# A change to a kernel

A Trainium2 kernel in raw Bass. Each change is traced through the code before it is run; then its result is given, and at the end why.

## The inputs

From the reference program:

~~~python
D_MODEL = 1024
BATCH = 1
SEQ = 1024
DEPTH = 2
DEC_BATCH = 8
DEC_SEQ = 1
PAST_LEN = 8192
PAGE_SIZE = 128
N_MIXERS = 2
N_DN_LAYERS = (DEPTH + 1) // 2
N_S5_LAYERS = DEPTH // 2
DN_QK_HEADS = 8
DN_V_HEADS = 16
DN_HEAD_K = 128
DN_HEAD_V = 128
DN_KEY_DIM = DN_QK_HEADS * DN_HEAD_K
DN_VAL_DIM = DN_V_HEADS * DN_HEAD_V
DN_CONV_DIM = 2 * DN_KEY_DIM + DN_VAL_DIM
DN_CONV_W = 4
DN_CHUNK = 64
DN_IN_DIM = DN_CONV_DIM + DN_VAL_DIM + 2 * DN_V_HEADS
S5_GROUP = 16
S5_GROUPS = D_MODEL // S5_GROUP
S5_STATE = 64
FFN_HIDDEN = -(-(8 * D_MODEL) // (3 * 256)) * 256
EPS = 1e-6
kernel_name = 'hybrid_gdn_s5_decoder_step'
~~~

The reference program's inputs, by name, type and shape:

~~~text
x_prompt: float32 [1, 1024, 1024]
x_sample: float32 [8, 1, 1024]
state_dn_ssm: float32 [1, 8, 16, 128, 128]
state_dn_conv: float32 [1, 8, 3, 4096]
state_s5_re: float32 [1, 8, 64, 64]
state_s5_im: float32 [1, 8, 64, 64]
norm_mix_g: float32 [2, 1024]
norm_ffn_g: float32 [2, 1024]
final_norm_g: float32 [1024]
w_dn_in: float32 [1, 1024, 6176]
dn_conv_w: float32 [1, 4, 4096]
dn_a_log: float32 [1, 16]
dn_dt_bias: float32 [1, 16]
dn_norm_g: float32 [1, 128]
w_dn_out: float32 [1, 2048, 1024]
s5_a_re: float32 [1, 64, 64]
s5_a_im: float32 [1, 64, 64]
s5_log_dt: float32 [1, 64]
s5_b_re: float32 [1, 64, 64, 16]
s5_b_im: float32 [1, 64, 64, 16]
s5_c_re: float32 [1, 64, 16, 64]
s5_c_im: float32 [1, 64, 16, 64]
s5_d: float32 [1, 1024]
w_s5_glu: float32 [1, 1024, 2048]
w_ffn_in: float32 [2, 1024, 5632]
w_ffn_out: float32 [2, 2816, 1024]
~~~

## The kernel

This version passes the check below. Parts that the changes do not touch are left out, as marked.

~~~python
import math
from contextlib import ExitStack
import numpy as np
import concourse.bass as bass
from concourse import mybir
F32 = mybir.dt.float32
F32R = mybir.dt.float32r
ALU = mybir.AluOpType
AF = mybir.ActivationFunctionType
P = 128
D = 1024
KT = D // P
T = 1024
B = 8
N = T + B
NC3 = 3
NB = N // NC3
# ... lines 18 to 20 left out
FT = FF // P
UW = KT * P
# ... lines 23 to 29 left out
NPAIR = 32
PQ = 4
SR = NPAIR // PQ
XC = NBLK + 1 + B
UC = XC + B
NF = FT // 2
UNITS_MIX, UNITS_FFN, UNITS_GLU = 8, 6, 2
N_UNITS = 1 + HQK * UNITS_MIX + 2 * (FT // 2) * UNITS_FFN + KT * UNITS_GLU
def build(nc, dr, plan):
    ctx = ExitStack()
    with ctx:
        def sb(name, shape, dt=F32, c=ctx):
            return c.enter_context(nc.sbuf_tensor(name, shape, dt))
        def sem(name):
            return ctx.enter_context(nc.semaphore(name))
        x = sb("x", [P, KT, N])
        hhi = sb("hhi", [P, KT, N], F32R)
        hlo = sb("hlo", [P, KT, N], F32R)
        wtick = sb("wtick", [P, 2])
        wraw = sb("wraw", [P, 2, UW])
        whi = sb("whi", [P, 2, UW], F32R)
        wlo = sb("wlo", [P, 2, UW], F32R)
        ones = sb("ones", [P, P])
        ident = sb("ident", [P, P])
        gains = sb("gains", [P, 5, KT])
        ps = ctx.enter_context(nc.psum_tensor("ps", [P, 8, 512], F32))
        w_loaded = [sem("w_loaded0"), sem("w_loaded1")]
        w_hi = sem("w_hi")
        w_split = sem("w_split")
        lev_done = sem("lev_done")
        const_ready = sem("const_ready")
        in_x = sem("in_x")
        in_par = sem("in_par")
        in_conv = sem("in_conv")
        in_state = sem("in_state")
        out_conv = sem("out_conv")
        out_sp = sem("out_sp")
        out_state = sem("out_state")
        u_store = [sem(f"u_store{k}") for k in range(KT)]
        inner_in = [sem("inner_in0"), sem("inner_in1")]
        outer_in = [sem("outer_in0"), sem("outer_in1")]
        bc_in = sem("bc_in")
        ee_kept = sem("ee_kept")
        cp_kept = sem("cp_kept")
        wt_kept = sem("wt_kept")
        kk_kept = sem("kk_kept")
        y_store = sem("y_store")
        y_in = sem("y_in")
        s5_out = [sem("s5_out0"), sem("s5_out1")]
        out_y = sem("out_y")
        sems = {"PE": sem("pe_steps"), "ACT": sem("act_steps"), "DVE": sem("dve_steps"), "POOL": sem("pool_steps")}
        class Eng:
            def __init__(self, who, eng):
                self.who, self.e = who, eng
                self.n, self.seen, self.pfx, self.i = 0, {}, "", 0
            def begin(self, phase, i):
                self.i, self.pfx = i, f"{phase}{i}."
            def go(self, ins, *names):
                ins.then_inc(sems[self.who], 1)
                self.n += 1
                for name in names:
                    if name is not None:
                        plan[(self.who, self.pfx + name)] = self.n
                return ins
            def until(self, who, value):
                if value > self.seen.get(who, 0):
                    self.e.wait_ge(sems[who], value)
                    self.seen[who] = value
            def after(self, who, name):
                value = plan.get((who, self.pfx + name))
                if value is None:
                    plan["missing"].add((who, self.pfx + name))
                    value = 1
                self.until(who, value)
            def do(self, ins, *names):
                self.go(ins, *names)
                if self.who != "PE":
                    self.until(self.who, self.n)
# ... lines 108 to 110 left out
            def mark(self):
                self.do(nc.scalar.activation(eps_t[:, 1:2], eps_t[:, 0:1], AF.Copy), "marked")
            def end(self):
                plan[(self.who, self.pfx + "end")] = self.n
            def bank(self, name):
                b = plan.get(("bank", self.pfx + name))
                if b is None:
                    plan["missing"].add(("bank", self.pfx + name))
                    b = 0
                return b
            def meet(self):
                for who in sems:
                    value = plan.get((who, self.pfx + "end"), 0)
                    if value:
                        self.until(who, value)
        unit_base = {}
        ub = 0
        for ph, per, cnt in (("prolog", 1, 1), ("mix", UNITS_MIX, HQK), ("ffn0", UNITS_FFN, FT // 2),
                             ("glu", UNITS_GLU, KT), ("ffn1", UNITS_FFN, FT // 2)):
            unit_base[ph] = (ub, per)
            ub += per * cnt
        assert ub == N_UNITS
        def ffn_units(ph):
            b0 = unit_base[ph][0]
            out = []
            for f in range(NF + 1):
                if f < NF:
# ... lines 138 to 141 left out
        m0 = unit_base["mix"][0]
# ... lines 143 to 147 left out
        stream += [m0 + UNITS_MIX * (HQK - 1) + u for u in (6, 7)] + ffn_units("ffn0")
        stream += list(range(unit_base["glu"][0], unit_base["ffn1"][0])) + ffn_units("ffn1")
        place = {u: k for k, u in enumerate(stream)}
        glu0 = place[unit_base["glu"][0]]
        assert sorted(stream) == list(range(N_UNITS))
        def blk(n):
            return slice(n * NB, (n + 1) * NB)
        def unit(ph, i, u):
            base, per = unit_base[ph]
            return base + i * per + u
# ... lines 158 to 166 stand in the diff
                    w_h = whi[:, s, kt * P:(kt + 1) * P]
                    w_l = wlo[:, s, kt * P:(kt + 1) * P]
                    for w, r in ((w_h, hhi), (w_h, hlo), (w_l, hhi)):
                        ins = nc.tensor.matmul(out, w, r[:, kt, blk(n)], start=k == 0, stop=k == 3 * KT - 1)
# ... lines 171 to 176 stand in the diff
                m = 4 * half + mm
                for n in range(NC3):
                    out = ps[:, bank(m, n), 0:NB]
                    k = 0
                    for kt in range(2):
                        c = kt * 512 + mm * P
                        for w, r in ((whi, rhi), (whi, rlo), (wlo, rhi)):
                            ins = nc.tensor.matmul(out, w[:, s, c:c + P], r[:, kt, blk(n)], start=k == 0, stop=k == 5)
                            k += 1
                    p.go(ins, f"out{m}.{n}")
            plan[("PE", f"unit{u}")] = p.n
        def add_out(v):
            for m in range(KT):
                for n in range(NC3):
                    v.after("PE", f"out{m}.{n}")
                    v.do(nc.vector.tensor_tensor(x[:, m, blk(n)], ps[:, 3 * (m % 2) + n, 0:NB], x[:, m, blk(n)], ALU.add), f"x{m}.{n}")
        def norm_pe(p, banks=0):
            for kt in range(KT):
                p.after("ACT", f"sq{kt}")
                for n in range(NC3):
                    ins = nc.tensor.matmul(ps[:, banks + n, 0:NB], ones[:, :], nsq[:, kt % 2, blk(n)], start=kt == 0, stop=kt == KT - 1)
                p.do(ins, f"ss{kt}")
        LOGEXP = "natural_log_exp_and_others"
        def norm_act(a):
            nc.scalar.preload_act_table_set(LOGEXP)
            for kt in range(KT):
                if kt >= 2:
                    a.after("PE", f"ss{kt - 2}")
                a.do(nc.scalar.activation(nsq[:, kt % 2, :], x[:, kt, :], AF.Square), f"sq{kt}")
            a.after("PE", f"ss{KT - 1}")
# ... lines 207 to 225 stand in the diff
        sc = sb("sc", [P, 5, NPAIR])
        dskip = sb("dskip", [32, KT, PQ])
        R = lambda k: sc[:, kept[k]] if k in kept else tsc[:, k]
        mixc = ctx.enter_context(ExitStack())
        mix = {}
        def m_(name, shape):
            mix[name] = sb(name, shape, F32, mixc)
            return mix[name]
# ... lines 234 to 260 left out
        nsq = qkv[:, 0:2]
        nr = zb[:, 1]
        nh = qkv[:, 2:4]
        ba = zb[:, 0]
# ... lines 265 to 273 stand in the diff
                ins = nc.tensor.transpose(ps[:, 0, c * 32:(c + 1) * 32], ba[0:32, c * P:(c + 1) * P], ident[0:32, 0:32])
            ins = nc.tensor.transpose(ps[0:B, 1, 0:32], ba[0:32, T:N], ident[0:32, 0:32])
            p.do(ins, "bat")
            p.after("DVE", "g")
            nc.tensor.matmul(ps[:, 2, 0:128], upin[:, :], tabs[:, 1].rearrange("p c h -> p (c h)"), start=True, stop=True)
            nc.tensor.matmul(ps[:, 2, 128:256], slow[:, :], tabs[:, 1].rearrange("p c h -> p (c h)"), start=True, stop=True)
# ... lines 280 to 289 stand in the diff
            a.after("DVE", "z")
            a.e.wait_ge(in_par, 16 * 6)
            a.do(nc.scalar.activation(bst[:, 1, :], bst[:, 0, :], AF.Exp, scale=-1.0), "eb")
            a.do(nc.scalar.activation(bst[:, 3, :], bst[:, 3, :], AF.Exp, scale=-1.0), "ez")
            a.do(nc.scalar.activation(bst[:, 5, 0:HV], alog[:, 0, :], AF.Exp), "ea")
            a.do(nc.scalar.activation(R(0), par[:, 2], AF.Exp), "dt")
            a.do(nc.scalar.activation(bst[:, 3, :], bst[:, 3, :], AF.Ln, bias=1.0), "ln")
            a.after("PE", "cum")
            a.do(nc.scalar.activation(tabs[:, 2:5].rearrange("p t c h -> p (t c h)"), ps[:, 2, 0:384], AF.Exp), "tab")
            a.do(nc.scalar.activation(stab[:, 0].rearrange("p h b -> p (h b)"), ps[:, 3, 0:128], AF.Exp), "stab")
            a.after("DVE", "rth")
# ... lines 301 to 307 stand in the diff
            v.e.wait_ge(in_par, 16 * 6)
            for t in range(2):
                src = ps[:, 0, 0:256].rearrange("p (c f) -> p c f", f=32)[:, :, 16 * t:16 * t + 16]
                v.do(V.tensor_copy(bst[:, 2 * t, 0:nb_].rearrange("p (c h) -> p c h", h=HV), src))
# ... lines 312 to 321 left out
            v.after("ACT", "ln")
# ... lines 323 to 360 left out
        def mix_pe(p):
# ... lines 362 to 364 left out
            def use(b, who, name):
                if b in held:
                    p.after(*held[b])
                held[b] = (who, name)
                plan[("bank", p.pfx + name)] = b
                return b
            def take(who, name):
                nonlocal dense
                dense += 1
                return use(DENSE[(dense - 1) % 7], who, name)
# ... lines 375 to 378 left out
            def dense_steps(i, t):
                u = unit("mix", i, t)
                s = wait_weights(p, u)
                for n in range(NC3):
                    b = take("ACT", f"{i}.cv{t}.{n}" if t < 4 else f"{i}.z{t - 4}.{n}")
                    k = 0
                    for kt in range(KT):
                        w_h = whi[:, s, kt * P:(kt + 1) * P]
                        w_l = wlo[:, s, kt * P:(kt + 1) * P]
# ... lines 388 to 399 left out
                p.go(nc.tensor.matmul(ps[:, b, 0:2 * w], ones[:, :], gate_buf(w), start=True, stop=True), g + "ones")
# ... lines 401 to 468 left out
            def slot(i, q, s):
# ... lines 470 to 523 left out
                piece = piece_at(q, s)
# ... lines 525 to 590 left out
        def mix_act(a):
# ... lines 592 to 607 left out
            def root(i, j):
                g = f"{i}."
                for n in range(NC3):
                    a.after("PE", g + f"nk{j}.{n}")
                    a.go(A.activation(sqr[j][:, blk(n)], ps[:, a.bank(g + f"ln{j}.{n}"), 0:NB], AF.Ln, bias=eps_t[:, 0:1]), g + f"ln{j}.{n}")
                a.after("ACT", g + f"ln{j}.{NC3 - 1}")
                a.go(A.activation(sqr[j], sqr[j], AF.Exp, scale=-0.5), g + f"nr{j}")
# ... lines 615 to 644 left out
            def slot(i, q, s):
# ... lines 646 to 650 left out
                if s == 4 and q % 2:
                    k = 2 * i + q // 2 + 1
                    if k < 2 * HQK:
                        a.e.wait_ge(out_state, 16 * k)
                        A.dma_start(S0[:, :, :], dr["sin"][k // 2, :, B * (k % 2):B * (k % 2 + 1)]).then_inc(in_state, 16)
# ... lines 656 to 671 left out
                if h is not None and s == 11:
                    a.after("DVE", f"{i}.snew{h}.1")
                    A.dma_start(dr["sout"][i, :, B * h:B * (h + 1)], S0[:, :, :]).then_inc(out_state, 16)
            def state_out(i):
                a.after("DVE", f"{i}.{NQ - 1}.S{QCH - 1}")
                A.dma_start(dr["sp"][i], S[:, :, :]).then_inc(out_sp, 16)
            A.dma_start(cst[:, :, :, :], dr["cin"][0]).then_inc(in_conv, 16)
            A.dma_start(S0[:, :, :], dr["sin"][0, :, 0:B]).then_inc(in_state, 16)
            for i in range(HQK):
# ... lines 681 to 704 left out
                A.dma_start(dr["cso"][i], cso[:, :, :, :]).then_inc(out_conv, 16)
                A.dma_start(dr["cpo"][i], cpo[:, :, :]).then_inc(out_conv, 16)
                if i + 1 < HQK:
                    A.dma_start(cst[:, :, :, :], dr["cin"][i + 1]).then_inc(in_conv, 16)
# ... lines 709 to 743 left out
        def mix_dve(v):
# ... lines 745 to 859 left out
            def slot(i, q, s):
# ... lines 861 to 863 left out
                piece = piece_at(q, s - 1)
# ... lines 865 to 996 left out
        def rotation(p):
            held = [None] * 8
            turn = 0
            def take(who, name):
                nonlocal turn
                b = turn % 8
                if held[b] is not None:
                    p.after(*held[b])
                held[b] = (who, name)
                plan[("bank", p.pfx + name)] = b
                turn += 1
                return b
            return take
# ... lines 1010 to 1018 stand in the diff
                            project(p, unit(ph, f, 2 * j + 1), lambda n: take("DVE", f"ab{f}.{j}.{n}"), f"u{f}.{j}.")
# ... lines 1020 to 1042 stand in the diff
                    if f < NF:
                        if f >= 2:
                            a.after("PE", f"out{f - 2}.{KT - 1}.{NC3 - 1}")
                        for j in range(2):
                            for n in range(NC3):
                                a.after("PE", f"g{f}.{j}.{n}")
                                if f >= 1:
                                    a.after("DVE", f"ab{f - 1}.{j}.{n}")
                                a.go(nc.scalar.activation(sg[:, j, blk(n)], ps[:, a.bank(f"sg{f}.{j}.{n}"), 0:NB], AF.Silu), f"sg{f}.{j}.{n}")
                            if ph == "ffn0" and j == 0 and 0 <= f - 3 < SR:
                                table_act_drain(a, f - 3)
                            if ph == "ffn0" and j == 1 and f == 0:
                                a.after("DVE", "red")
                                a.go(nc.scalar.activation(tsc[:, 8:10].rearrange("p a b -> p (a b)"), tsc[:, 3:5].rearrange("p a b -> p (a b)"), AF.Sin), "trig")
                            for n in range(NC3):
                                a.after("DVE", f"ab{f}.{j}.{n}")
                                a.go(nc.scalar.activation(ahi[:, f % 2, j, blk(n)], ab[:, j, blk(n)], AF.Copy), f"ahi{f}.{j}.{n}")
# ... lines 1060 to 1069 stand in the diff
                for f in range(NF + 1):
                    if f < NF:
                        side = table_dve(v, f) if ph == "ffn0" else iter(())
                        share = 1400 if f == 0 else 7600 if f == 1 else 4300
                        def aside():
                            left = share
                            while left > 0:
                                left -= next(side, share)
                        for j in range(2):
                            for n in range(NC3):
                                v.after("PE", f"u{f}.{j}.{n}")
                                v.after("ACT", f"sg{f}.{j}.{n}")
                                v.go(V.tensor_tensor(ab[:, j, blk(n)], ps[:, v.bank(f"ab{f}.{j}.{n}"), 0:NB], sg[:, j, blk(n)], ALU.mult), f"ab{f}.{j}.{n}")
                                if n >= 1:
                                    low(f, j, n - 1)
                                if n < NC3 - 1:
                                    aside()
                            low(f, j, NC3 - 1)
                            if j == 0:
                                aside()
                        for _ in side:
# ... lines 1091 to 1100 stand in the diff
        ab = sb("ab", [P, 2, N])
        n_sq, n_r, n_h = sg, sb("n_r", [P, N]), ab
        rf = {"sg": sg, "ab": ab}
        lam = sb("lam", [P, 2, 9, NPAIR])
# ... lines 1105 to 1122 left out
        ahi = f_("ahi", [P, 2, 2, N], F32R)
        alo = f_("alo", [P, 2, 2, N], F32R)
# ... lines 1125 to 1152 left out
        keep_tab = nc.dram_tensor("keep_tab", (SR, P, TABW), F32, kind="Internal").ap()
        keep_ee = nc.dram_tensor("keep_ee", (SR, P, 2, PQ, NBLK), F32, kind="Internal").ap()
        keep_u = nc.dram_tensor("keep_u", (SR, P, STEP, UC), F32, kind="Internal").ap()
        keep_y = nc.dram_tensor("keep_y", (SR, P, STEP, XC), F32, kind="Internal").ap()
# ... lines 1157 to 1301 left out
        def table_act_start(a, f):
# ... lines 1303 to 1310 left out
            if 0 <= r < SR:
                if r:
                    a.after("DVE", f"bp{r - 1}")
                A.dma_start(bq[:, :, :, :], dr["b"][r]).then_inc(bc_in, 16)
                A.dma_start(cq[:, :, :, :], dr["c"][r]).then_inc(bc_in, 16)
# ... lines 1316 to 1330 left out
        def s5_sync(s):
            sp = s.e
            s.begin("s5", 0)
            def inputs(r):
# ... lines 1335 to 1339 left out
                sp.dma_start(tab[o][:, 0:TWT], keep_tab[r, :, 0:TWT]).then_inc(inner_in[o], 16)
                sp.wait_ge(u_store[r], 16)
                sp.dma_start(uu[r % 3][:, :, :], keep_u[r].rearrange("(g c) j n -> (c j) g n", c=G16)).then_inc(inner_in[o], 16)
            def tables(r):
# ... lines 1344 to 1348 left out
                sp.dma_start(tab[o][:, TWT:TABW], keep_tab[r, :, TWT:TABW]).then_inc(outer_in[o], 16)
                sp.dma_start(eel[o][:, :, :, :], keep_ee[r]).then_inc(outer_in[o], 16)
                sp.dma_start(xp[o][:, :, :, NBLK + 1:XC], dr["s5i"][r]).then_inc(outer_in[o], 16)
            def store_u(kt):
                s.after("DVE", f"hs{kt}")
                sp.dma_start(keep_u[kt], hs[:, kt % 3]).then_inc(u_store[kt], 16)
            for who in ("PE", "ACT", "DVE"):
                s.until(who, plan.get((who, "ffn00.end"), 1))
            sp.wait_ge(ee_kept, 16 * SR)
            sp.wait_ge(cp_kept, 16 * SR)
            sp.wait_ge(wt_kept, 16 * SR)
            sp.wait_ge(kk_kept, 32 * STEP * SR)
# ... lines 1361 to 1366 left out
            for kt in range(KT):
                sp.wait_ge(u_store[kt], 16)
            inputs(1)
            tables(1)
            for r in range(SR):
# ... lines 1372 to 1374 left out
                for j in range(STEP):
                    sp.dma_start(keep_y[r].rearrange("(g c) j n -> j c g n", c=G16)[j], yg[G16 * j:G16 * (j + 1), :, :]).then_inc(y_store, 16)
# ... lines 1377 to 1379 left out
                sp.dma_start(dr["s5o"][r], sto[r % 2][:, :, :, :]).then_inc(s5_out[r % 2], 16)
# ... lines 1381 to 1383 left out
                sp.wait_ge(y_store, 16 * STEP * (r + 1))
                sp.dma_start(yl, keep_y[r].rearrange("p j n -> p (j n)")).then_inc(y_in, 16)
        def s5_pool(g):
# ... lines 1387 to 1390 left out
            g.e.wait_ge(ee_kept, 16 * SR)
            g.e.wait_ge(cp_kept, 16 * SR)
            g.e.wait_ge(wt_kept, 16 * SR)
            g.e.wait_ge(kk_kept, 32 * STEP * SR)
# ... lines 1395 to 1397 left out
            for r in range(SR):
# ... lines 1399 to 1403 left out
                if r >= 2:
                    g.e.wait_ge(s5_out[o], 16 * (r // 2))
# ... lines 1406 to 1423 left out
        def s5_dve(v):
# ... lines 1425 to 1471 left out
        def s5_pe(p):
# ... lines 1473 to 1507 left out
        def s5_act(a):
            A = nc.scalar
            norm_act(a)
            def inner(r):
# ... lines 1512 to 1515 left out
                for c in range(2):
                    a.after("PE", f"vv{r}.{c}")
                    for p0, p1 in ((0, 3), (3, PQ)):
                        a.go(A.activation(vv[:, c, p0:p1], ps[:, 2 * c + p0 // 3, 0:(p1 - p0) * UC].rearrange("p (a b) -> p a b", b=UC), AF.Copy), f"vv{r}")
# ... lines 1520 to 1531 left out
            def high(r):
                a.e.wait_ge(y_in, 16 * (r + 1))
                yt = yl3[:, :, 0:NBLK].rearrange("p j c -> p c j")
                a.go(A.activation(hhi[:, r, 0:T].rearrange("p (c j) -> p c j", j=STEP), yt, AF.Copy))
                a.do(A.activation(hhi[:, r, T:N], yl3[:, 0, NBLK + 1:XC], AF.Copy), f"hi{r}")
            inner(0)
            for r in range(SR):
                if r + 1 < SR:
# ... lines 1540 to 1543 left out
            high(SR - 1)
        def glu_pe(p):
            free = [None] * 8
            k = 0
            def take(drain):
                nonlocal k
                b = k % 8
                if free[b] is not None:
                    p.after(*free[b])
                free[b] = drain
                k += 1
                return b
            for m in range(KT):
                project(p, unit("glu", m, 0), lambda n: take(("DVE", f"ab{m}.{n}")), f"a{m}.")
                project(p, unit("glu", m, 1), lambda n: take(("ACT", f"sig{m}.{n}")), f"b{m}.")
        def glu_act(a):
            k = 3
            for m in range(KT):
                for n in range(NC3):
# ... lines 1563 to 1565 left out
                    a.go(nc.scalar.activation(rf["sg"][:, 0, blk(n)], ps[:, k % 8, 0:NB], AF.Sigmoid), f"sig{m}.{n}")
                    k += 1
                k += 3
        def glu_dve(v):
            V = nc.vector
            k = 0
            for m in range(KT):
                for n in range(NC3):
                    v.after("ACT", f"sig{m}.{n}")
                    if m >= 1:
                        v.after("DVE", f"x{m - 1}.{n}")
                    v.go(V.tensor_tensor(rf["ab"][:, 0, blk(n)], ps[:, k % 8, 0:NB], rf["sg"][:, 0, blk(n)], ALU.mult), f"ab{m}.{n}")
                    k += 1
                k += 3
# ... lines 1580 to 1591 stand in the diff
        def program(who, eng, table):
            nonlocal nsq, nr, nh
            E = Eng(who, eng)
            for ph, cnt in PH:
                if ph == "prolog":
                    nsq, nr, nh = base_nrm
                else:
                    nsq, nr, nh = n_sq, n_r, n_h
                for i in range(cnt):
                    E.begin(ph, i)
                    table[ph](E)
                    E.end()
                    E.meet()
        @block.sync
        def _(sp):
# ... lines 1607 to 1613 stand in the diff
                        sp.wait_ge(w_split, k - 1)
                    sp.dma_start(wraw[:, k % 2, :], dr["w"][stream[k]]).then_inc(w_loaded[k % 2], 16)
            weights(0, glu0 + 4)
            s5_sync(Eng("SP", sp))
            weights(glu0 + 4, N_UNITS)
        @block.gpsimd
        def _(pool):
            G = nc.gpsimd
            G.memset(ones[:, :], 1.0)
            G.memset(wtick[:, :], 0.0)
            G.memset(eps_t[:, 0:1], EPS).then_inc(const_ready, 1)
# ... lines 1625 to 1629 left out
            select(ident[:, :], ones[:, :], [[-1, P]], 0, 1, ALU.is_equal)
            select(upin[:, :], ones[:, :], [[1, P]], 0, -1)
            select(incl[:, :], incl[:, :], [[1, P]], 0, -1, fill=-30000.0)
            select(slow[:, :], ones[:, :], [[-1, P]], -1, 1).then_inc(const_ready, 1)
# ... lines 1634 to 1651 left out
            G.memset(eps_t[:, 2:3], 0.0).then_inc(const_ready, 1)
            def split(k0, k1):
                for k in range(k0, k1):
                    slot = k % 2
                    pool.wait_ge(w_loaded[slot], 16 * (k // 2 + 1))
                    if k >= 2:
                        pool.wait_ge(sems["PE"], plan.get(("PE", f"unit{stream[k - 2]}"), 1))
                    G.tensor_tensor(wtick[:, 1:2], wtick[:, 0:1], wtick[:, 0:1], ALU.add)
                    G.tensor_copy(whi[:, slot, :], wraw[:, slot, :]).then_inc(w_hi, 1)
                    pool.wait_ge(w_hi, k + 1)
                    G.tensor_tensor(wlo[:, slot, :], wraw[:, slot, :], whi[:, slot, :].bitcast(F32), ALU.subtract).then_inc(w_split, 1)
# ... lines 1663 to 1688 stand in the diff
        @block.tensor
        def _(pe):
            program("PE", pe, pe_t)
def _shapes():
    return {
        "x": (P, KT, N), "w": (N_UNITS, P, UW), "gains": (P, 5, KT), "alog": (P, 2, HV), "cw": (P, HQK, 4, CONVW),
        "ng": (P, 1), "cin": (HQK, P, 4, 3, B), "sin": (HQK, P, 2 * B, P), "par": (P, 3, NPAIR),
        "b": (SR, P, 2, PQ, G16), "c": (SR, P, 2, PQ, G16), "s5i": (SR, P, 2, PQ, B), "d": (P, KT),
    }, {
        "y": (P, KT, N), "sp": (HQK, P, 2, P), "sout": (HQK, P, 2 * B, P), "cpo": (HQK, P, 4, 3),
        "cso": (HQK, P, 4, 3, B), "s5o": (SR, P, 2, PQ, 1 + B),
    }
def program(nc, plan):
    ins, outs = _shapes()
    dr = {k: nc.dram_tensor("in_" + k, s, F32, kind="ExternalInput").ap() for k, s in ins.items()}
    dr |= {k: nc.dram_tensor("out_" + k, s, F32, kind="ExternalOutput").ap() for k, s in outs.items()}
    dr |= {k: nc.dram_tensor("scr_" + k, (D, N), F32, kind="Internal").ap() for k in ("us", "ys")}
    build(nc, dr, plan)
def kernel(**inp):
    import concourse.bacc as _bacc
    from concourse.bass_utils import run_bass_kernel_spmd as _run
    I = {k: np.asarray(v) for k, v in inp.items()}
    A = {}
# ... lines 1712 to 1715 left out
    def out_unit(w, k, half):
        return w[k * P:(k + 2) * P, half * 512:(half + 1) * 512].reshape(2, P, 512).transpose(1, 0, 2).reshape(P, UW)
    wi, wo = I["w_dn_in"][0], I["w_dn_out"][0]
    kd, vd = HQK * P, HV * P
    ba = np.zeros((D, P), np.float32)
    ba[:, 0:2 * HV] = wi[:, 2 * kd + 2 * vd:]
    units = [proj_unit(ba, 0)]
    for g in range(HQK):
        for c in (kd + g * P, g * P, 2 * kd + 2 * g * P, 2 * kd + (2 * g + 1) * P, 2 * kd + vd + 2 * g * P, 2 * kd + vd + (2 * g + 1) * P):
            units.append(proj_unit(wi, c))
        units += [out_unit(wo, 2 * g, 0), out_unit(wo, 2 * g, 1)]
    def ffn(l):
        w1, w2 = I["w_ffn_in"][l], I["w_ffn_out"][l]
        for f in range(0, FT, 2):
            for j in range(2):
                units.append(proj_unit(w1, (f + j) * P))
                units.append(proj_unit(w1, FF + (f + j) * P))
            units.extend([out_unit(w2, f, 0), out_unit(w2, f, 1)])
    ffn(0)
    for m in range(KT):
        units.append(proj_unit(I["w_s5_glu"][0], m * P))
        units.append(proj_unit(I["w_s5_glu"][0], D + m * P))
    ffn(1)
    A["w"] = np.stack(units)
    nm, nf = I["norm_mix_g"], I["norm_ffn_g"]
    A["gains"] = np.stack([nm[0], nf[0], nm[1], nf[1], I["final_norm_g"]]).reshape(5, KT, P).transpose(2, 0, 1)
# ... lines 1742 to 1752 left out
    def rounds(re, im):
        t = np.stack([gp(re), gp(im)], 1)
        return t.reshape(P, 2, SR, PQ, t.shape[-1]).transpose(2, 0, 1, 3, 4)
# ... lines 1756 to 1761 left out
    plan = {}
    for _ in range(2):
# ... lines 1764 to 1787 left out
~~~

## The check

Each version is built for the chip and then run in the instruction-level simulator with its race detector on. The run must end, and the outputs must be finite and agree with the reference within bounds. A version can fail by a data race, a semaphore race, a deadlock, NaN or inf, wrong values, a read of memory that it has not written, or a refusal by the build. The simulator fills memory that was never written with NaN and refuses most reads of bytes that still belong to an earlier tile.

## Change 1, to the kernel above

~~~diff
--- before.py
+++ after.py
@@ -158,9 +158,11 @@
         def wait_weights(p, u):
             p.e.wait_ge(w_split, place[u] + 1)
             return place[u] % 2
-        def project(p, u, bank, name):
+        def project(p, u, bank, name, ready=None):
             s = wait_weights(p, u)
             for n in range(NC3):
+                if ready is not None:
+                    ready(n)
                 out = ps[:, bank(n), 0:NB]
                 k = 0
                 for kt in range(KT):
@@ -171,6 +173,21 @@
                         k += 1
                 p.go(ins, f"{name}{n}")
             plan[("PE", f"unit{u}")] = p.n
+        def project_pair(p, units, banks, names, ready):
+            at = [wait_weights(p, u) for u in units]
+            for n in range(NC3):
+                ready(n)
+                for u, s, bank, name in zip(units, at, banks, names):
+                    out = ps[:, bank(n), 0:NB]
+                    k = 0
+                    for kt in range(KT):
+                        w_h = whi[:, s, kt * P:(kt + 1) * P]
+                        w_l = wlo[:, s, kt * P:(kt + 1) * P]
+                        for w, r in ((w_h, hhi), (w_h, hlo), (w_l, hhi)):
+                            ins = nc.tensor.matmul(out, w, r[:, kt, blk(n)], start=k == 0, stop=k == 3 * KT - 1)
+                            k += 1
+                    p.go(ins, f"{name}{n}")
+                    plan[("PE", f"unit{u}")] = p.n
         def project_out(p, u, half, rhi, rlo, bank):
             s = wait_weights(p, u)
             for mm in range(4):
@@ -207,19 +224,69 @@
             for n in range(NC3):
                 a.do(nc.scalar.activation(nr[:, blk(n)], ps[:, n, 0:NB], AF.Ln, bias=eps_t[:, 0:1], scale=1.0 / D))
             a.do(nc.scalar.activation(nr[:, :], nr[:, :], AF.Exp, scale=-0.5), "rms")
-        def norm_hi(a):
+        RING = 6
+        def ring(buf, k):
+            return buf[:, :, :].rearrange("p a n -> p (a n)")[:, k % RING * NB:(k % RING + 1) * NB]
+        def square_by(n, kt, last=False):
+            if last:
+                return "DVE" if n == 2 and kt % 2 else "ACT"
+            return "DVE" if (n == 0 and kt % 2) or (n == 1 and kt < 4) else "ACT"
+        def sums(p, n, bank, last=False):
+            w = "f" if last else ""
+            b = bank("ACT", w + f"ln{n}")
             for kt in range(KT):
-                a.after("DVE", f"h{kt}")
-                a.do(nc.scalar.activation(hhi[:, kt, :], nh[:, kt % 2, :], AF.Copy), f"hi{kt}")
-        def norm_dve(v, gi):
+                p.after(square_by(n, kt, last), w + f"sq{n}.{kt}")
+                p.go(nc.tensor.matmul(ps[:, b, 0:NB], ones[:, :], ring(nsq, KT * n + kt), start=kt == 0, stop=kt == KT - 1), w + f"ss{n}.{kt}")
+        def square(e, n, kt, ready=None, last=False):
+            w = "f" if last else ""
+            k = KT * n + kt
+            if k >= RING:
+                e.after("PE", w + f"ss{(k - RING) // KT}.{(k - RING) % KT}")
+            if ready is not None:
+                ready(n, kt)
+            if e.who == "ACT":
+                e.go(nc.scalar.activation(ring(nsq, k), x[:, kt, blk(n)], AF.Square), w + f"sq{n}.{kt}")
+            else:
+                e.go(nc.vector.tensor_tensor(ring(nsq, k), x[:, kt, blk(n)], x[:, kt, blk(n)], ALU.mult), w + f"sq{n}.{kt}")
+        def root(a, n, last=False):
+            w = "f" if last else ""
+            a.after("PE", w + f"ss{n}.{KT - 1}")
+            a.do(nc.scalar.activation(nr[:, blk(n)], ps[:, a.bank(w + f"ln{n}"), 0:NB], AF.Ln, bias=eps_t[:, 0:1], scale=1.0 / D), w + f"ln{n}")
+            a.do(nc.scalar.activation(nr[:, blk(n)], nr[:, blk(n)], AF.Exp, scale=-0.5), w + f"rms{n}")
+        def norm_blocks_act(a, ready=None):
+            nc.scalar.preload_act_table_set(LOGEXP)
+            mine = [(n, kt) for n in range(NC3) for kt in range(KT) if square_by(n, kt) == "ACT"]
+            ahead = [s for s in mine if KT * s[0] + s[1] < KT + RING]
+            rest = mine[len(ahead):]
+            for n, kt in ahead:
+                square(a, n, kt, ready)
+            for n in range(NC3):
+                root(a, n)
+                for kt in range(KT):
+                    a.after("DVE", f"h{n}.{kt}")
+                    a.go(nc.scalar.activation(hhi[:, kt, blk(n)], ring(nh, KT * n + kt), AF.Copy), f"hi{n}.{kt}")
+                    if rest and (n == 0 or kt < 2):
+                        square(a, *rest.pop(0), ready)
+        def norm_blocks_dve(v, gi, ready=None):
+            V = nc.vector
+            for n in range(2):
+                for kt in range(KT):
+                    if square_by(n, kt) == "DVE":
+                        square(v, n, kt, ready)
             v.e.wait_ge(in_par, 16 * 6)
-            v.after("ACT", "rms")
-            for kt in range(KT + 1):
-                if kt < KT:
-                    v.do(nc.vector.scalar_tensor_tensor(nh[:, kt % 2, :], x[:, kt, :], gains[:, gi, kt:kt + 1], nr[:, :], ALU.mult, ALU.mult), f"h{kt}")
-                if kt >= 1:
-                    v.after("ACT", f"hi{kt - 1}")
-                    v.do(nc.vector.tensor_tensor(hlo[:, kt - 1, :], nh[:, (kt - 1) % 2, :], hhi[:, kt - 1, :].bitcast(F32), ALU.subtract), f"lo{kt - 1}")
+            for k in range(NC3 * KT + 2):
+                n, kt = divmod(k, KT)
+                if n < NC3:
+                    if k >= RING:
+                        v.after("DVE", f"lo{(k - RING) // KT}.{(k - RING) % KT}")
+                    v.after("ACT", f"rms{n}")
+                    v.go(V.scalar_tensor_tensor(ring(nh, k), x[:, kt, blk(n)], gains[:, gi, kt:kt + 1], nr[:, blk(n)], ALU.mult, ALU.mult), f"h{n}.{kt}")
+                if k >= 2:
+                    n, kt = divmod(k - 2, KT)
+                    v.after("ACT", f"hi{n}.{kt}")
+                    v.go(V.tensor_tensor(hlo[:, kt, blk(n)], ring(nh, k - 2), hhi[:, kt, blk(n)].bitcast(F32), ALU.subtract), f"lo{n}.{kt}")
+        def normed(p, n):
+            p.after("DVE", f"lo{n}.{KT - 1}")
         eps_t = sb("eps_t", [P, 4])
         par = sb("par", [P, 3, NPAIR])
         kept = {0: 0, 1: 1, 2: 2, 7: 3, 19: 4}
@@ -265,9 +332,12 @@
         bst = dwork[:, 0:8].rearrange("p a b c -> p a (b c)")
         def pro_pe(p):
             p.e.wait_ge(const_ready, 1)
-            norm_pe(p)
-            p.after("DVE", f"lo{KT - 1}")
-            project(p, unit("prolog", 0, 0), lambda n: 3 + n, "ba")
+            def low_bank(who, name):
+                plan[("bank", p.pfx + name)] = int(name[-1])
+                return int(name[-1])
+            for n in range(NC3):
+                sums(p, n, low_bank)
+            project(p, unit("prolog", 0, 0), lambda n: 3 + n, "ba", lambda n: normed(p, n))
             p.after("ACT", "ba")
             p.e.wait_ge(const_ready, 6)
             for c in range(KT):
@@ -280,10 +350,8 @@
             nc.tensor.matmul(ps[:, 2, 256:384], ones[:, :], tabs[:, 1].rearrange("p c h -> p (c h)"), start=True, stop=True)
             p.do(nc.tensor.matmul(ps[:, 3, 0:256], ones[0:B, :], bst[0:B, 7, 0:256], start=True, stop=True), "cum")
         def pro_act(a):
-            a.e.wait_ge(in_x, 16)
             a.e.wait_ge(const_ready, 1)
-            norm_act(a)
-            norm_hi(a)
+            norm_blocks_act(a, lambda n, kt: a.e.wait_ge(in_x, 16 * (n + 1)) if kt == 0 or (n, kt) == (1, 4) else None)
             for n in range(NC3):
                 a.after("PE", f"ba{n}")
                 a.do(nc.scalar.activation(ba[:, blk(n)], ps[:, 3 + n, 0:NB], AF.Copy), "ba")
@@ -301,7 +369,7 @@
             a.do(nc.scalar.activation(R(7), R(1), AF.Exp))
             a.do(nc.scalar.activation(R(19), R(1), AF.Exp, scale=float(STEP)), "m8")
         def pro_dve(v):
-            norm_dve(v, 0)
+            norm_blocks_dve(v, 0, lambda n, kt: v.e.wait_ge(in_x, 16 * (n + 1)) if (n, kt) in ((0, 1), (1, 0)) else None)
             V = nc.vector
             v.after("PE", "bat")
             nb_ = KT * HV
@@ -1010,9 +1078,17 @@
         def ffn_pe(ph):
             def body(p):
                 take = rotation(p)
+                sums(p, 0, take)
+                sums(p, 1, take)
+                def block_ready(n):
+                    normed(p, n)
+                    if n == 1:
+                        sums(p, 2, take)
                 for f in range(NF + 1):
                     if f < NF:
-                        for j in range(2):
+                        if f == 0:
+                            project_pair(p, (unit(ph, 0, 0), unit(ph, 0, 1)), (lambda n: take("ACT", f"sg0.0.{n}"), lambda n: take("DVE", f"ab0.0.{n}")), ("g0.0.", "u0.0."), block_ready)
+                        for j in range(1 if f == 0 else 0, 2):
                             project(p, unit(ph, f, 2 * j), lambda n: take("ACT", f"sg{f}.{j}.{n}"), f"g{f}.{j}.")
                             if ph == "ffn0" and j == 0 and 0 <= f - 3 < SR:
                                 table_pe(p, f - 3, take)
@@ -1020,23 +1096,36 @@
                     if f >= 1:
                         e = f - 1
                         p.after("DVE", f"alo{e}.1.{NC3 - 1}")
-                        for half in range(2):
-                            s = wait_weights(p, unit(ph, e, 4 + half))
-                            for mm in range(4):
-                                m = 4 * half + mm
+                        def piece(m, n):
+                            s = wait_weights(p, unit(ph, e, 4 + m // 4))
+                            out = ps[:, take("DVE", f"x{e}.{m}.{n}"), 0:NB]
+                            q = 0
+                            for kt in range(2):
+                                c = kt * 512 + m % 4 * P
+                                for w, r in ((whi, ahi), (whi, alo), (wlo, ahi)):
+                                    ins = nc.tensor.matmul(out, w[:, s, c:c + P], r[:, e % 2, kt, blk(n)], start=q == 0, stop=q == 5)
+                                    q += 1
+                            p.go(ins, f"out{e}.{m}.{n}")
+                            if n == NC3 - 1:
+                                plan[("PE", f"unit{unit(ph, e, 4 + m // 4)}")] = p.n
+                        if ph == "ffn1" and f == NF:
+                            for n in range(NC3):
+                                for m in range(KT):
+                                    piece(m, n)
+                                if n:
+                                    sums(p, n - 1, take, True)
+                            sums(p, NC3 - 1, take, True)
+                        else:
+                            for m in range(KT):
                                 for n in range(NC3):
-                                    out = ps[:, take("DVE", f"x{e}.{m}.{n}"), 0:NB]
-                                    q = 0
-                                    for kt in range(2):
-                                        c = kt * 512 + mm * P
-                                        for w, r in ((whi, ahi), (whi, alo), (wlo, ahi)):
-                                            ins = nc.tensor.matmul(out, w[:, s, c:c + P], r[:, e % 2, kt, blk(n)], start=q == 0, stop=q == 5)
-                                            q += 1
-                                    p.go(ins, f"out{e}.{m}.{n}")
-                            plan[("PE", f"unit{unit(ph, e, 4 + half)}")] = p.n
+                                    piece(m, n)
             return body
+        def store_y(a, n, k0, k1):
+            a.after("DVE", f"y{n}.{k1 - 1}")
+            nc.scalar.dma_start(dr["y"][:, k0:k1, blk(n)], x[:, k0:k1, blk(n)]).then_inc(out_y, 16)
         def ffn_act(ph):
             def body(a):
+                norm_blocks_act(a)
                 for f in range(NF + 1):
                     if ph == "ffn0":
                         table_act_start(a, f)
@@ -1060,10 +1149,29 @@
                         if ph == "ffn0" and 0 <= f - 2 < SR:
                             a.after("DVE", f"ee{f - 2}")
                             nc.scalar.dma_start(keep_ee[f - 2], ee[:, :, :, :]).then_inc(ee_kept, 16)
+                if ph == "ffn1":
+                    nc.scalar.preload_act_table_set(LOGEXP)
+                    added = lambda n, kt: a.after("DVE", f"x{NF - 1}.{kt}.{n}")
+                    mine = [(n, kt) for n in range(NC3) for kt in range(KT) if square_by(n, kt, True) == "ACT"]
+                    for n, kt in mine[:KT + RING]:
+                        square(a, n, kt, added, True)
+                    root(a, 0, True)
+                    for n, kt in mine[KT + RING:]:
+                        square(a, n, kt, added, True)
+                    root(a, 1, True)
+                    store_y(a, 0, 0, KT)
+                    root(a, 2, True)
+                    store_y(a, 1, 0, KT)
+                    store_y(a, 2, 0, KT // 2)
+                    store_y(a, 2, KT // 2, KT)
+                    a.e.wait_ge(out_y, 16 * 4)
+                    for k in range(2):
+                        a.e.wait_ge(s5_out[k], 16 * SR // 2)
             return body
         def ffn_dve(ph):
             def body(v):
                 V = nc.vector
+                norm_blocks_dve(v, 1 if ph == "ffn0" else 3)
                 def low(f, j, n):
                     v.after("ACT", f"ahi{f}.{j}.{n}")
                     v.go(V.tensor_tensor(alo[:, f % 2, j, blk(n)], ab[:, j, blk(n)], ahi[:, f % 2, j, blk(n)].bitcast(F32), ALU.subtract), f"alo{f}.{j}.{n}")
@@ -1091,10 +1199,19 @@
                             pass
                     if f >= 1:
                         e = f - 1
-                        for m in range(KT):
-                            for n in range(NC3):
-                                v.after("PE", f"out{e}.{m}.{n}")
-                                v.go(V.tensor_tensor(x[:, m, blk(n)], ps[:, v.bank(f"x{e}.{m}.{n}"), 0:NB], x[:, m, blk(n)], ALU.add), f"x{e}.{m}.{n}")
+                        ends = ph == "ffn1" and f == NF
+                        for m, n in ([(m, n) for n in range(NC3) for m in range(KT)] if ends else [(m, n) for m in range(KT) for n in range(NC3)]):
+                            v.after("PE", f"out{e}.{m}.{n}")
+                            v.go(V.tensor_tensor(x[:, m, blk(n)], ps[:, v.bank(f"x{e}.{m}.{n}"), 0:NB], x[:, m, blk(n)], ALU.add), f"x{e}.{m}.{n}")
+                if ph == "ffn1":
+                    added = lambda n, kt: v.after("DVE", f"x{NF - 1}.{kt}.{n}")
+                    for kt in range(1, KT, 2):
+                        square(v, NC3 - 1, kt, added, True)
+                    for n in range(NC3):
+                        v.after("ACT", f"frms{n}")
+                        for kt in range(KT):
+                            v.after("DVE", f"x{NF - 1}.{kt}.{n}")
+                            v.go(V.scalar_tensor_tensor(x[:, kt, blk(n)], x[:, kt, blk(n)], gains[:, 4, kt:kt + 1], nr[:, blk(n)], ALU.mult, ALU.mult), f"y{n}.{kt}")
             return body
         mixc.close()
         sg = sb("sg", [P, 2, N])
@@ -1580,12 +1697,7 @@
                 for n in range(NC3):
                     v.after("DVE", f"ab{m}.{n}")
                     v.go(V.tensor_tensor(x[:, m, blk(n)], x[:, m, blk(n)], rf["ab"][:, 0, blk(n)], ALU.add), f"x{m}.{n}")
-        def fin_dve(v):
-            V = nc.vector
-            v.after("ACT", "rms")
-            for kt in range(KT):
-                v.do(V.scalar_tensor_tensor(x[:, kt, :], x[:, kt, :], gains[:, 4, kt:kt + 1], nr[:, :], ALU.mult, ALU.mult), f"y{kt}")
-        PH = [("prolog", 1), ("mix", 1), ("n1", 1), ("ffn0", 1), ("s5", 1), ("glu", 1), ("n3", 1), ("ffn1", 1), ("fin", 1)]
+        PH = [("prolog", 1), ("mix", 1), ("ffn0", 1), ("s5", 1), ("glu", 1), ("ffn1", 1)]
         nothing = lambda e: None
         base_nrm = (nsq, nr, nh)
         block = ctx.enter_context(nc.Block())
@@ -1607,7 +1719,8 @@
             for k, (dst, src) in enumerate(((gains, "gains"), (alog, "alog"), (cw, "cw"), (ng, "ng"), (par, "par"))):
                 sp.dma_start(dst[tuple([slice(None)] * len(dst.shape))], dr[src]).then_inc(in_par, 16)
             sp.dma_start(dskip[:, :, :], dr["d"].rearrange("(q m) k -> m k q", m=32), allow_slow_non_contiguous=True).then_inc(in_par, 16)
-            sp.dma_start(x[:, :, :], dr["x"]).then_inc(in_x, 16)
+            for n in range(NC3):
+                sp.dma_start(x[:, :, blk(n)], dr["x"][:, :, blk(n)]).then_inc(in_x, 16)
             def weights(k0, k1):
                 for k in range(k0, k1):
                     if k >= 2:
@@ -1663,26 +1776,12 @@
             split(0, glu0 + 2)
             s5_pool(Eng("POOL", pool))
             split(glu0 + 2, N_UNITS)
-        act_t = {"prolog": pro_act, "mix": mix_act, "n1": lambda a: (norm_act(a), norm_hi(a)), "ffn0": ffn_act("ffn0"), "s5": s5_act, "glu": glu_act, "n3": lambda a: (norm_act(a), norm_hi(a)), "ffn1": ffn_act("ffn1"), "fin": norm_act}
-        dve_t = {"prolog": pro_dve, "mix": mix_dve, "n1": lambda v: norm_dve(v, 1), "ffn0": ffn_dve("ffn0"), "s5": s5_dve, "glu": glu_dve, "n3": lambda v: norm_dve(v, 3), "ffn1": ffn_dve("ffn1"), "fin": fin_dve}
-        pe_t = {"prolog": pro_pe, "mix": mix_pe, "n1": norm_pe, "ffn0": ffn_pe("ffn0"), "s5": s5_pe, "glu": glu_pe, "n3": norm_pe, "ffn1": ffn_pe("ffn1"), "fin": norm_pe}
-        def with_dma(ph, fn):
-            def body(a):
-                A = nc.scalar
-                if ph == "fin":
-                    fn(a)
-                    for kt in range(KT):
-                        a.after("DVE", f"y{kt}")
-                        A.dma_start(dr["y"][:, kt], x[:, kt, :]).then_inc(out_y, 16)
-                    a.e.wait_ge(out_y, 16 * KT)
-                    for k in range(2):
-                        a.e.wait_ge(s5_out[k], 16 * SR // 2)
-                else:
-                    fn(a)
-            return body
+        act_t = {"prolog": pro_act, "mix": mix_act, "ffn0": ffn_act("ffn0"), "s5": s5_act, "glu": glu_act, "ffn1": ffn_act("ffn1")}
+        dve_t = {"prolog": pro_dve, "mix": mix_dve, "ffn0": ffn_dve("ffn0"), "s5": s5_dve, "glu": glu_dve, "ffn1": ffn_dve("ffn1")}
+        pe_t = {"prolog": pro_pe, "mix": mix_pe, "ffn0": ffn_pe("ffn0"), "s5": s5_pe, "glu": glu_pe, "ffn1": ffn_pe("ffn1")}
         @block.scalar
         def _(act):
-            program("ACT", act, {ph: with_dma(ph, act_t[ph]) for ph, _ in PH})
+            program("ACT", act, act_t)
         @block.vector
         def _(dve):
             program("DVE", dve, dve_t)
~~~

### Trace

1. Hunks in order.
   - `project` gains `ready`; `project_pair` is new and interleaves two weight units over the three blocks.
   - `norm_hi`/`norm_dve` become `square`, `sums`, `root`, `norm_blocks_act`, `norm_blocks_dve`, with six-slot rings of NB columns in `nsq` and `nh`.
   - `pro_pe`: sums into banks 0 to 2, projection into 3 to 5.
   - `pro_act`/`pro_dve`: in place of one wait for `in_x` at 16, waits at 16, 32 and 48.
   - `ffn_pe`: sums for blocks 0 and 1 first, block 2 inside `block_ready`; the last out pieces of ffn1 go block by block.
   - `ffn_act`/`ffn_dve`: norm in front, final norm and `out_y` stores behind.
   - Phases n1, n3 and fin go.
   - SP: one load of `x` becomes three, all on `in_x`.
   - The program tables shrink.

2. Ring shapes. N = 1032, NB = 344, so [P, 2, N] flattens to 2064 = 6 × 344 columns. Slot k % 6 covers 344 columns, and the last slot is 1720 to 2064. `qkv[:, 0:2]`, `qkv[:, 2:4]`, `sg` and `ab` are each sliced with three indices. A 344-column fp32 output is 1376 bytes, inside a 2 KiB bank. The shapes hold.

3. Input loads. SP runs `for n in range(NC3): sp.dma_start(x[:, :, blk(n)], dr["x"][:, :, blk(n)]).then_inc(in_x, 16)`. Nothing waits between the three issues. All three may be in flight, each adding up to 16 to one semaphore.

4. Who waits? ACT's lambda gives, at (0,0), `wait_ge(in_x, 16)`; at (1,4), 32; at (2,0), 48. DVE waits for 16 at (0,1) and 32 at (1,0). Can the value 16 be reached without block 0 having landed? The Trainium skill (DMA: Bandwidth & Descriptors) says that each participating engine posts its own increment, that completion is not FIFO per issuing engine, and that two DMAs in flight on one semaphore let a wait pass on the later one's early completions. It asks for one semaphore per in-flight slot. So, for example, 12 increments of block 0 plus 4 of block 1 meet the 16. Only the wait at 48 needs every increment.

5. Does another line order them? The old code had one DMA and one wait at 16. `in_par` has six DMAs, but its printed waits are all for 16 * 6, the full total. `u_store` has one semaphore per kt for stores issued on the same SP queue. No line separates the `in_x` increments, so the waits at 16 and 32 can be met by different increments. The reads of `x[:, 0, blk(0)]` by `square` are then unordered with the load too. This is the first wait on data that ACT meets in the prolog.

6. The prolog otherwise. PE runs `sums` for 0, 1, 2 and only then waits on `normed(p, 0)`. ACT's own squares are k = 0, 2, 4, 6, 12 to 23; DVE's are 1, 3, 5, 7, 8 to 11. Those with k < 14 on ACT are six, so `rest` is k = 14 to 23. In the loop for n = 0 eight are popped (14 to 21); k = 21 needs ss of k = 15, which PE reaches without waiting on any `lo`. For n = 1, k = 22 needs ss2.0, reachable since PE's sums come first. The chain closes here.

7. The same in ffn0. PE runs sums 0 and 1, then `project_pair`. At n = 1, `block_ready` first does `normed(p, n)`, a wait for DVE lo1.7, and only afterwards `sums(p, 2, take)`. What precedes lo1.7 on DVE? In `norm_blocks_dve`, lo of k - 2 = 15 comes at trip k = 17. Trip k = 16 has n = 2 and executes `v.after("ACT", f"rms{n}")`, a wait for rms2.

8. rms2 comes from `root(a, 2)`, which waits for ss2.7. That is in `sums(p, 2, take)`, behind PE's wait for lo1.7. Thus PE waits for lo1.7, DVE waits for rms2, and ACT for ss2.7: a cycle. A second cycle lies on ACT: after hi1.0 it pops k = 22, which waits for ss of 16 = ss2.0, while hi1.7, which lo1.7 needs, stands later in ACT's order. Does `until` skip the wait through `seen`? PE has not passed lo1.7 earlier in this phase, and ACT has seen no later PE count, so no. ffn0 cannot finish.

9. `project_pair` weights. Prolog and mix are 1 + 64 = 65 units, so ffn0 starts at place 65; if the first two units of the left-out ordering are adjacent, they sit in slots 1 and 0. Of PE, the split of place 66 needs only `unit{stream[64]}`, already done. `plan[("PE", f"unit{u}")]` ends at the n = 2 value, so neither slot is freed early.

10. Final norm and output. `store_y` waits for the last scaled tile of its block; four stores reach 64 and the wait is `16 * 4`, the total. The scaling reads x after `x{NF - 1}.{kt}.{n}` and `frms{n}`, and `frms` follows all squares of the block through `fss`. In-place scaling is therefore ordered behind the squares. `nsq` is `sg`, whose last reader is DVE's final `ab`, done before the adds that `added` waits for.

11. Rebuilt plan. Names inside a phase carry its prefix (`ffn00.`, `ffn10.`), and the final ones an extra `f`, so `rms0` and `frms0` do not collide. The removed `fin` waits for `out_y` and `s5_out` reappear in `ffn_act`.

12. Weighing. Two faults stand. The cycle in ffn0 is certain, but it is met only after the prolog and the whole mix. The shared `in_x` with partial waits is a structural fault of the first trips, independent of timing for a detector that compares the concurrent increments with the wait. No printed line suggests that the raw build finds the semaphore cycle before the run. The forecast is that the semaphore race on `in_x` is reported first, with the deadlock behind it as the main alternative.

Verdict before the run: it fails with a semaphore race (chance of passing: 2 in 100).

### Result

The version failed with a semaphore race.

~~~text
SemaphoreRace: DVE (I-5918) waits for semaphore $106 in_x >= 16, which can be met by SP (I-58) (incremented it to 16) and also by SP (I-60) (incremented it to 48): on hardware the wait may pass after either.
~~~

## Trying a fix

Steps 4 and 5 found it: DVE (I-5918) wants `in_x >= 16`, and SP's loads I-58 and I-60 both increment $106. Each block needs its own semaphore. Steps 7 and 8 also require ffn's block-2 sums ahead of `normed(p, 1)`.

~~~diff
--- before.py
+++ after.py
@@ -59,5 +59,5 @@
         lev_done = sem("lev_done")
         const_ready = sem("const_ready")
-        in_x = sem("in_x")
+        in_x = [sem(f"in_x{n}") for n in range(NC3)]
         in_par = sem("in_par")
         in_conv = sem("in_conv")
@@ -352,5 +352,5 @@
         def pro_act(a):
             a.e.wait_ge(const_ready, 1)
-            norm_blocks_act(a, lambda n, kt: a.e.wait_ge(in_x, 16 * (n + 1)) if kt == 0 or (n, kt) == (1, 4) else None)
+            norm_blocks_act(a, lambda n, kt: a.e.wait_ge(in_x[n], 16) if kt == 0 or (n, kt) == (1, 4) else None)
             for n in range(NC3):
                 a.after("PE", f"ba{n}")
@@ -370,5 +370,5 @@
             a.do(nc.scalar.activation(R(19), R(1), AF.Exp, scale=float(STEP)), "m8")
         def pro_dve(v):
-            norm_blocks_dve(v, 0, lambda n, kt: v.e.wait_ge(in_x, 16 * (n + 1)) if (n, kt) in ((0, 1), (1, 0)) else None)
+            norm_blocks_dve(v, 0, lambda n, kt: v.e.wait_ge(in_x[n], 16) if (n, kt) in ((0, 1), (1, 0)) else None)
             V = nc.vector
             v.after("PE", "bat")
@@ -1082,7 +1082,7 @@
                 sums(p, 1, take)
                 def block_ready(n):
-                    normed(p, n)
                     if n == 1:
                         sums(p, 2, take)
+                    normed(p, n)
                 for f in range(NF + 1):
                     if f < NF:
@@ -1721,5 +1721,5 @@
             sp.dma_start(dskip[:, :, :], dr["d"].rearrange("(q m) k -> m k q", m=32), allow_slow_non_contiguous=True).then_inc(in_par, 16)
             for n in range(NC3):
-                sp.dma_start(x[:, :, blk(n)], dr["x"][:, :, blk(n)]).then_inc(in_x, 16)
+                sp.dma_start(x[:, :, blk(n)], dr["x"][:, :, blk(n)]).then_inc(in_x[n], 16)
             def weights(k0, k1):
                 for k in range(k0, k1):
~~~

Each load now has its own semaphore, and 16 is its full count; DVE reaches block 2 behind `rms2`, after ACT's wait. In ffn, squares 22 and 23 need only `h1.0`, `h1.1` and the sums `ss2.0`, `ss2.1`, so PE can finish `ss2.7` before waiting for `lo1.7`. Bank order is unchanged. Two more semaphores are needed. The left-out weight order and the untested final norm are the remaining risks. Chance of passing: 85 in 100.

The patched version passed the check.

The run confirms that the three semaphores and the new order pass the check together; the patched version was not run on a chip. The reorder in `block_ready` was not tested alone, so its need rests on the trace's recount. The patch cures the fault and keeps the three overlapping loads. It also moves the block 2 sums in ffn ahead of PE's wait for `lo1.7`; the block 1 projection stood behind those sums already.

## Why change 1 failed

The rule comes from the Trainium skill (DMA: Bandwidth & Descriptors): a DMA's semaphore counts separate engine completions, so two DMAs in flight on one semaphore can fill each other's count.

Before the change, one load and one wait at 16 left nothing else to fill the count.

A chip would be exposed as well: `square` could read bytes not yet landed (not run).

The trace in hindsight. The verdict was right. Steps 3 to 5 decided it and hold: three loads unseparated on one semaphore, and partial waits. One clause of step 10 is wrong, and nothing rests on it: `store_y(a, 2, 0, KT // 2)` waits for `y2.3`, the last tile of the half that it stores, not the last of its block. The message names DVE's wait, where step 5 traced ACT's; both waits at 16 have the same flaw. The result settles the doubt about which fault is reported first. The cycle of steps 7 and 8 holds on recount, but the failing version's run did not show it, and no run had the `in_x` repair without the reorder. The patched version does not have the cycle. Step 9 rested on the left-out unit order, and said so.

To carry over. When one load is split into several DMAs issued back to back, check that any wait for part of their total is on a semaphore that no DMA outside those it counts can increment while they are in flight.
